# Adaptively normalised hybrid block: gated spatial mixing, state-space branch, feed-forward

A Trainium2 kernel in Tile, and a series of changes to it. Each change is traced through the code, then its result is given.

The kernel normalises and modulates 512 tokens of width 1024, keeps activations and weights as F32R high and low parts, and multiplies them with the three-matmul `mm3` (`mains` during start-up). Weights arrive through `weight`, which loads two entries ahead into "raw" tiles and splits them on Scalar and Vector or GpSimd. The state-space, spatial and modulation side work is queued with `later` and emitted by `tick` between projection blocks and halfway through them. PSUM is divided into five "mm" and three "sx" banks, and most SBUF tiles share the 43 slots of tag "b". Tile supplies semaphores and slots, while the `InOrder` wrappers keep the instructions of Tensor, Vector, Scalar and Sync in code order, those of the last three only during start-up.

## The inputs

The reference program's inputs, by name, type and shape:

~~~text
x: float32 [1, 512, 1024]
c: float32 [1, 1024]
w_mod: float32 [1, 1024, 6144]
b_mod: float32 [1, 6144]
w_in: float32 [1, 1024, 10272]
gm_norm_w: float32 [1, 1024]
gm_ws: float32 [1, 8, 128, 128]
gm_bs: float32 [1, 8, 128]
conv_w: float32 [1, 4, 4096]
conv_b: float32 [1, 4096]
dt_bias: float32 [1, 32]
a_log: float32 [1, 32]
d_skip: float32 [1, 32]
ssm_norm_w: float32 [1, 2048]
w_branch_gm: float32 [1, 1024, 1024]
w_branch_ssm: float32 [1, 2048, 1024]
w_out: float32 [1, 1024, 1024]
w_ff1: float32 [1, 1024, 4096]
w_ff2: float32 [1, 4096, 1024]
final_norm_w: float32 [1024]
~~~

## The kernel

This version passes the check below.

~~~python
from contextlib import ExitStack
import concourse.bass as bass
import concourse.tile as tile
from concourse import mybir
from concourse.masks import make_identity
from concourse._compat import with_exitstack
F32 = mybir.dt.float32
F32R = mybir.dt.float32r
AF = mybir.ActivationFunctionType
ALU = mybir.AluOpType
PSUM = bass.MemoryType.PSUM
DRAM = bass.MemoryType.DRAM
P = 128
S = 512
D = 1024
NT = S // P
KB = D // P
DFF = 4096
EPS = 1e-6
NH = 32
MASKED = -30000.0
OU, OV, OZ, OX, OB, OC, ODT, OGA, OGB = 0, 1024, 2048, 4096, 6144, 7168, 8192, 8224, 9248
AHEAD = 2
MOD_PE = 3
POOL_L = {("ga", 0), ("ga", 1), ("gm", 0), ("ga", 2), ("wo", 1, 0), ("wo", 1, 1), ("f1", 0, 0), ("f1", 0, 1)}
NB = 43
@with_exitstack
def hybrid_block(ctx: ExitStack, tc: tile.TileContext, x, c, w_mod, b_mod, w_in, gm_norm_w, gm_ws,
                 gm_bs, conv_w, conv_b, dt_bias, a_log, d_skip, ssm_norm_w, w_branch_gm,
                 w_branch_ssm, w_out, w_ff1, w_ff2, final_norm_w, out):
    nc = tc.nc
    pool = nc.gpsimd
    class InOrder:
        def __init__(self, eng, on):
            self.eng, self.on, self.last = eng, on, None
        def __getattr__(self, name):
            fn = getattr(self.eng, name)
            def call(*a, **k):
                r = fn(*a, **k)
                if self.on and self.last is not None:
                    tc.add_manual_dep(r.ins, self.last.name,
                                      mybir.DependencyInfo(mybir.DependencyClass.NoSync, mybir.DependencyReason.DATA),
                                      reason="order")
                self.last = r.ins
                return r
            return call
    pe, dve, act = InOrder(nc.tensor, True), InOrder(nc.vector, True), InOrder(nc.scalar, True)
    sp = InOrder(nc.sync, True)
    cst = ctx.enter_context(tc.tile_pool(name="cst", bufs=1))
    big = ctx.enter_context(tc.tile_pool(name="big", bufs=1))
    psp = ctx.enter_context(tc.tile_pool(name="psp", bufs=1, space=PSUM))
    drm = ctx.enter_context(tc.tile_pool(name="drm", bufs=1, space=DRAM))
    uid = [0]
    def nm(s):
        uid[0] += 1
        return f"{s}_{uid[0]}"
    def const(shape, name, dt=F32):
        return cst.tile(shape, dt, tag=name, name=name)
    def blk(name, dt=F32, n=512):
        return big.tile([P, n], dt, tag="b", name=nm(name), bufs=NB)
    def small(name, n):
        return big.tile([P, n], F32, tag="sm", name=nm(name), bufs=16)
    def wide(name):
        return big.tile([P, 1024], F32, tag="cr", name=nm(name), bufs=4)
    def rawt(name):
        return big.tile([P, 2048], F32, tag="raw", name=nm(name), bufs=3)
    def whl():
        H = big.tile([P, 1024], F32R, tag="wH", name=nm("wH"), bufs=4)
        L = big.tile([P, 1024], F32R, tag="wL", name=nm("wL"), bufs=4)
        return H, L
    def mm_bank():
        return psp.tile([P, 512], F32, tag="mm", name=nm("mm"), bufs=5)
    def sx_bank():
        return psp.tile([P, 512], F32, tag="sx", name=nm("sx"), bufs=3)
    def mul(o, a, b):
        dve.tensor_tensor(o, in0=a, in1=b, op=ALU.mult)
    def add(o, a, b):
        dve.tensor_tensor(o, in0=a, in1=b, op=ALU.add)
    def stt(o, a, s, b, op0, op1):
        dve.scalar_tensor_tensor(o, in0=a, scalar=s, in1=b, op0=op0, op1=op1)
    def low(L, src, H, eng=None):
        (eng or dve).tensor_tensor(L, in0=src, in1=H.bitcast(F32), op=ALU.subtract)
    def split(src, name):
        H, L = blk(name + "H", F32R), blk(name + "L", F32R)
        act.copy(H, src)
        low(L, src, H)
        return H, L
    mm, tr = pe.matmul, pe.transpose
    pend, unit = [], [0]
    def later(n, fn):
        pend.append((unit[0] + n, fn))
    def tick(n=0.5):
        unit[0] += n
        while True:
            due = [e for e in pend if e[0] <= unit[0]]
            if not due:
                break
            for e in due:
                pend.remove(e)
                e[1]()
    wreq, wpos, wdone = [], {}, {}
    wnext = [0]
    def want(key, views, shape):
        wpos[key] = len(wreq)
        wreq.append((key, views, shape))
    def emit_w(i, after=()):
        if after:
            with tc.issue_after(after[0]):
                return emit_w(i, after[1:])
        key, views, (nk, ncol) = wreq[i]
        leng = pool if key in POOL_L else dve
        raw = rawt("raw")
        rv = raw.rearrange("p (k n) -> p k n", k=nk)
        o = 0
        for v in views:
            n = v.shape[1]
            sp.dma_start(rv[:, :, o:o + n], v.rearrange("(k p) n -> p k n", p=P))
            o += n
        Hs, Ls = [], []
        for j in range(2):
            H, L = whl()
            act.copy(H, raw[:, j * 1024:(j + 1) * 1024])
            low(L, raw[:, j * 1024:(j + 1) * 1024], H, leng)
            Hs.append(H.rearrange("p (k n) -> p k n", n=ncol))
            Ls.append(L.rearrange("p (k n) -> p k n", n=ncol))
        wdone[key] = (Hs, Ls, nk // 2)
    def weight(key, *after):
        i = wpos[key]
        while wnext[0] < min(len(wreq), i + 1 + AHEAD):
            emit_w(wnext[0], after[:1] if wnext[0] == i else after)
            wnext[0] += 1
        Hs, Ls, h = wdone.pop(key)
        def get(k, a, b):
            return Hs[k // h][:, k % h, a:b], Ls[k // h][:, k % h, a:b]
        return get
    def mm3(ps, lh, ll, rh, rl, first, last):
        mm(ps, lhsT=lh, rhs=rh, start=first, stop=False)
        mm(ps, lhsT=lh, rhs=rl, start=False, stop=False)
        mm(ps, lhsT=ll, rhs=rh, start=False, stop=last)
    def projA(ps, w, col, actH, actL, nk=KB, k0=0, first=True, last=True, t0=0, t1=S, halfway=True):
        for k in range(nk):
            if k == 4 and halfway:
                tick()
            lh, ll = w(k, col, col + P)
            mm3(ps[:, t0:t1], lh, ll, actH[k0 + k][:, t0:t1], actL[k0 + k][:, t0:t1],
                first and k == 0, last and k == nk - 1)
    W = w_in[0]
    for h in range(2):
        want(("v1", h), [W[h * 512:(h + 1) * 512, OV + 512:OV + 1024]], (4, 512))
    for j in range(2):
        want(("u", j), [W[:, OU + j * 256:OU + (j + 1) * 256]], (8, 256))
    want(("u", 2), [W[:, OU + 512:OU + 640], W[:, ODT:ODT + P]], (8, 256))
    for kind, j in (("ga", 0), ("ga", 1), ("gm", 0), ("ga", 2), ("gm", 1), ("ga", 3), ("gm", 2), ("gm", 3)):
        if kind == "ga":
            want(("ga", j), [W[:, OGA + j * 256:OGA + (j + 1) * 256]], (8, 256))
        else:
            want(("gm", j), [w_branch_gm[0][:, j * 256:(j + 1) * 256]], (8, 256))
    for g in range(8):
        want(("bc", g), [W[:, OB + g * P:OB + (g + 1) * P], W[:, OC + g * P:OC + (g + 1) * P]], (8, 256))
        want(("xs", g), [W[:, OX + g * 256:OX + (g + 1) * 256]], (8, 256))
        want(("z", g), [W[:, OZ + g * 256:OZ + (g + 1) * 256]], (8, 256))
    for j in range(4):
        want(("gb", j), [W[:, OGB + j * 256:OGB + (j + 1) * 256]], (8, 256))
    for j in range(4):
        for h in (1, 0):
            want(("ssm", j, h), [w_branch_ssm[0][h * D:(h + 1) * D, j * 256:(j + 1) * 256]], (8, 256))
    for n in range(2):
        for h in range(2):
            want(("wo", n, h), [w_out[0][h * 512:(h + 1) * 512, n * 512:(n + 1) * 512]], (4, 512))
    for f in range(2):
        for j in range(8):
            c0 = f * 2048 + j * 256
            want(("f1", f, j), [w_ff1[0][:, c0:c0 + 256]], (8, 256))
        for n in range(2):
            for q in range(4):
                r0 = f * 2048 + q * 512
                want(("f2", f, n, q), [w_ff2[0][r0:r0 + 512, n * 512:(n + 1) * 512]], (4, 512))
    xt = [[blk("x"), blk("x")] for _ in range(NT)]
    def x_load(eng, t, j):
        eng.dma_start(xt[t][j], x[0, t * P:(t + 1) * P, j * 512:(j + 1) * 512])
    crow = const([KB, P], "crow")
    brow = const([16, P], "brow")
    pool.dma_start(brow, b_mod[0, 0:2 * D].rearrange("(r p) -> r p", p=P))
    def mod_load(k):
        raw = rawt("mod").rearrange("p (a k b) -> p a k b", k=8, a=2)
        for j in range(2):
            c0 = j * D + k * P
            sp.dma_start(raw[:, j], w_mod[0][:, c0:c0 + P].rearrange("(k p) n -> p k n", p=P))
        return raw
    C0 = OU + 640
    def start_load(k, eng=sp):
        raw = wide("w0")
        eng.dma_start(raw[:, 0:896], W[k * P:(k + 1) * P, C0:C0 + 896])
        return raw
    for t in (0, 1):
        for j in range(2):
            x_load(act, t, j)
    sp.dma_start(crow, c.rearrange("a (r p) -> (a r) p", p=P))
    modraw = [mod_load(0)]
    for t in (2, 3):
        for j in range(2):
            x_load(sp, t, j)
    ones = const([P, P], "ones")
    dve.memset(ones, 1.0)
    ident = const([P, P], "ident")
    make_identity(nc, ident)
    onesr = const([P, P], "onesr", F32R)
    dve.tensor_copy(onesr, ones)
    sel = const([P, P], "sel")
    pool.affine_select(out=sel, in_=ones, compare_op=ALU.is_ge, fill=0.0, base=-(P - 1),
                       pattern=[[0, P]], channel_multiplier=1)
    startraw = [start_load(0, pool)]
    for k in range(1, KB):
        modraw.append(mod_load(k))
        startraw.append(start_load(k))
    epsc = const([P, 1], "epsc")
    dve.memset(epsc, EPS)
    spinps = sx_bank()
    def spin(n, ps=spinps):
        for _ in range(n):
            mm(ps[:, 0:P], lhsT=ones, rhs=ones, start=True, stop=True)
    def rstd_of(ss, n):
        r = small("rstd", 1)
        act.activation(r, ss, AF.Sqrt, bias=epsc, scale=1.0 / n)
        r2 = small("rstd", 1)
        dve.reciprocal(r2, r)
        return r2
    def sqacc(dst, p):
        act.activation(blk("junk")[:, 0:p.shape[1]], p, AF.Square, accum_out=dst)
    def sumsq(parts):
        accs = small("acc", len(parts))
        for i, p in enumerate(parts):
            sqacc(accs[:, i:i + 1], p)
        ss = small("ss", 1)
        add(ss, accs[:, 0:1], accs[:, 1:2])
        return ss
    spin(5)
    cps = sx_bank()
    tr(out=cps[:, 0:KB], in_=crow, identity=ident[0:KB, 0:KB])
    cact = const([P, KB], "cact")
    act.activation(cact, cps[:, 0:KB], AF.Silu)
    act.activation(small("r", 1), epsc, AF.Sqrt)
    cact32 = const([P, KB, 32], "cact32")
    dve.tensor_copy(cact32, cact.unsqueeze(2).broadcast_to([P, KB, 32]))
    spin(4)
    tr(out=cps[:, 16:32], in_=brow, identity=ident[0:16, 0:16])
    bm = const([P, KB, 2], "bm")
    dve.tensor_copy(bm[:, :, 0], cps[:, 16:24])
    dve.tensor_scalar(bm[:, :, 1], in0=cps[:, 24:32], scalar1=1.0, scalar2=None, op0=ALU.add)
    mrows = {}
    mcol = {}
    def mod_rows(k):
        ps = sx_bank()
        for r in range(2):
            for j in range(4):
                kk = 4 * r + j
                mm(ps[32 * j:32 * (j + 1), 0:256], lhsT=cact32[:, kk, :], rhs=modraw[k][:, :, kk, :],
                   start=r == 0, stop=r == 1, tile_position=(0, 32 * j))
        mrows[k] = blk("mrow")[:, 0:256]
        dve.tensor_copy(mrows[k], ps[:, 0:256])
    def mod_cols(k):
        ps = sx_bank()
        for a in range(2):
            tr(out=ps[:, a * P:(a + 1) * P], in_=mrows[k][:, a * P:(a + 1) * P], identity=ident)
        m = small("mc", 2)
        dve.tensor_reduce(m, in_=ps[:, 0:256].rearrange("p (a j r) -> p a j r", a=2, r=32)[:, :, :, 0],
                          axis=mybir.AxisListType.X, op=ALU.add)
        mcol[k] = small("mc", 2)
        add(mcol[k], m, bm[:, k, :])
    accm = {}
    def mod_acc(k, j0, j1):
        if j0 == 0:
            accm[k] = blk("macc")[:, 0:256]
        a = accm[k].rearrange("p (a b) -> p a b", a=2)
        for j in range(j0, j1):
            if j == 0:
                dve.tensor_scalar(a, in0=modraw[k][:, :, j, :], scalar1=cact[:, 0:1], scalar2=None, op0=ALU.mult)
            else:
                stt(a, modraw[k][:, :, j, :], cact[:, j:j + 1], a, ALU.mult, ALU.add)
    def mod_sum(k):
        ps = sx_bank()
        for a in range(2):
            mm(ps[:, a:a + 1], lhsT=accm[k][:, a * P:(a + 1) * P], rhs=ones[:, 0:1], start=True, stop=True)
        return ps
    def wide_pair(name):
        pair = [big.tile([P, KB, S], F32R, tag=f"hh{i}", name=nm(name), bufs=1) for i in range(2)]
        return pair, [pair[0][:, k, :] for k in range(KB)], [pair[1][:, k, :] for k in range(KB)]
    _, hH, hL = wide_pair("h")
    wstart = {}
    def start_H(k):
        wstart[k] = whl()
        act.copy(wstart[k][0][:, 0:896], startraw[k][:, 0:896])
    def start_L(k):
        H, L = wstart[k]
        dve.tensor_tensor(L[:, 0:896], in0=startraw[k][:, 0:896], in1=H[:, 0:896].bitcast(F32), op=ALU.subtract)
    def xn_t(ps, k, t):
        tr(out=ps[:, t * P:(t + 1) * P], in_=xt[t][k // 4][:, (k % 4) * P:(k % 4 + 1) * P], identity=ident)
    tps = [mm_bank(), mm_bank()]
    xnT = [None] + [blk("xnT") for _ in range(KB - 1)]
    accx = [small("acc", 2) for _ in range(NT)]
    ssx = [small("ss", 1) for _ in range(NT)]
    sqx = [small("sq", 1) for _ in range(NT)]
    rs = [small("rstd", 1) for _ in range(NT)]
    def xstat(t, root=True):
        sqacc(accx[t][:, 0:1], xt[t][0])
        dve.scalar_tensor_tensor(blk("junk"), in0=xt[t][1], scalar=1.0, in1=xt[t][1], op0=ALU.mult, op1=ALU.mult,
                                 accum_out=accx[t][:, 1:2])
        if root:
            xroot(t)
    def xroot(t):
        add(ssx[t], accx[t][:, 0:1], accx[t][:, 1:2])
        act.activation(sqx[t], ssx[t], AF.Sqrt, bias=epsc, scale=1.0 / D)
    def xscale(eng, t, c0, c1):
        o = xt[t][c0 // 512]
        eng.tensor_scalar(o[:, c0 % 512:c0 % 512 + c1 - c0], in0=o[:, c0 % 512:c0 % 512 + c1 - c0], scalar1=rs[t],
                          scalar2=None, op0=ALU.mult)
    def xn(t):
        dve.reciprocal(rs[t], sqx[t])
        xscale(dve, t, 0, 256)
        xn_first(t)
    def xn_first(t):
        for k in range(2):
            o = k * 256 + t % 2 * P
            tr(out=tps[t // 2][:, o:o + P], in_=xt[t][0][:, k * P:(k + 1) * P], identity=ident)
    def mod_act(o, xk, k):
        act.activation(o, xk, AF.Identity, bias=mcol[k][:, 0:1], scale=mcol[k][:, 1:2])
    hf0 = blk("h")
    def act_first(i):
        mod_act(hH[0][:, 256 * i:256 * i + 256], tps[i][:, 0:256], 0)
    def low_first(i):
        c = slice(256 * i, 256 * i + 256)
        xk = tps[i][:, 0:256]
        dve.tensor_scalar(hf0[:, c], in0=xk, scalar1=mcol[0][:, 1:2], scalar2=mcol[0][:, 0:1], op0=ALU.mult,
                          op1=ALU.add)
        low(hL[0][:, c], hf0[:, c], hH[0][:, c])
    def second(i):
        act.copy(xnT[1][:, 256 * i:256 * i + 256], tps[i][:, 256:512])
    spin(10)
    xstat(0)
    xn(0)
    spin(8)
    xstat(1)
    xn(1)
    spin(2)
    mod_rows(0)
    start_H(0)
    spin(4)
    xstat(2, root=False)
    mod_cols(0)
    act_first(0)
    xroot(2)
    vps = [mm_bank() for _ in range(NT)]
    spin(4, vps[2])
    ups = [mm_bank(), sx_bank(), sx_bank()]
    def mains(k, i, banks):
        WH, WL = wstart[k]
        for b in banks:
            w, h = (WL if i == 2 else WH), (hL if i == 1 else hH)[k]
            if b < 4:
                ps, lhsT, rhs = vps[b], h[:, b * P:(b + 1) * P], w[:, 384:896]
            else:
                ps, lhsT, rhs = ups[b - 4], w[:, (b - 4) * P:(b - 3) * P], h
            mm(ps, lhsT=lhsT, rhs=rhs, start=k == 0 and i == 0, stop=k == KB - 1 and i == 1)
    A2, B5, B7 = (0, 1), (2, 3, 5, 6, 4), tuple(range(7))
    mains(0, 0, A2)
    xstat(3)
    xn(2)
    spin(4, vps[2])
    xn(3)
    start_L(0)
    second(0)
    act_first(1)
    mains(0, 0, B5)
    mains(0, 2, A2)
    low_first(0)
    low_first(1)
    second(1)
    mains(0, 2, B5[:2])
    for t in range(NT):
        act.mul(xt[t][1], xt[t][1], rs[t])
    for t in range(NT):
        xscale(dve, t, 256, 512)
    mod_rows(1)
    mains(0, 2, B5[2:])
    mains(0, 1, A2)
    mod_cols(1)
    start_H(1)
    start_L(1)
    hfs = {}
    pool_at = None
    def h_slice(k):
        mod_act(hH[k], xnT[k], k)
        hfs[k] = blk("h")
        if k != 6:
            mod_act(hfs[k], xnT[k], k)
            return pool_at
        at = pool.tensor_scalar(hfs[k], in0=xnT[k], scalar1=mcol[k][:, 1:2], scalar2=mcol[k][:, 0:1], op0=ALU.mult,
                                op1=ALU.add)
        return at.ins
    h_slice(1)
    low(hL[1], hfs[1], hH[1])
    tp = sx_bank()
    for t in range(NT):
        xn_t(tp, 2, t)
    act.copy(xnT[2], tp)
    mains(0, 1, B5)
    start_H(2)
    for k in range(1, KB - 1):
        more = k + 2 < KB
        on_pe = k + 1 < MOD_PE
        mains(k, 0, B7[:2])
        if more:
            tp = sx_bank()
            for t in range(NT):
                xn_t(tp, k + 2, t)
            act.copy(xnT[k + 2], tp)
        mains(k, 0, B7[2:])
        if not on_pe:
            mod_acc(k + 1, 5, KB)
        start_L(k + 1)
        if on_pe:
            mains(k, 2, B7[:2])
            mod_rows(k + 1)
            mains(k, 2, B7[2:])
            mod_cols(k + 1)
            mains(k, 1, B7)
        else:
            mains(k, 2, B7)
            ps = mod_sum(k + 1)
            mcol[k + 1] = small("mc", 2)
            add(mcol[k + 1], ps[:, 0:2], bm[:, k + 1, :])
            mains(k, 1, B7)
        pool_at = h_slice(k + 1)
        if more:
            start_H(k + 2)
            mod_acc(k + 2, 0, 5)
        low(hL[k + 1], hfs[k + 1], hH[k + 1])
    mains(KB - 1, 0, B7)
    for b in B7:
        mains(KB - 1, 2, (b,))
        mains(KB - 1, 1, (b,))
    dve.on = act.on = sp.on = False
    with tc.issue_after(pool_at):
        r1 = const([P, P], "r1")
        pool.memset(r1, 0.0)
        wsr = wide("wsr")
        pool.dma_start(wsr.rearrange("p (g j) -> p g j", j=P), gm_ws[0].rearrange("g i j -> i g j"))
        pool.dma_start(r1[0:8], gm_norm_w[0].rearrange("(r p) -> r p", p=P))
        pool.dma_start(r1[32:48], ssm_norm_w[0].rearrange("(r p) -> r p", p=P))
        pool.dma_start(r1[64:96], conv_b[0].rearrange("(r p) -> r p", p=P))
        r2 = const([P, P], "r2")
        pool.dma_start(r2, conv_w[0].rearrange("t (b p) -> (t b) p", p=P))
        dtb = const([NH, 1], "dtb")
        pool.dma_start(dtb, dt_bias.rearrange("l h -> h l"))
        nega = const([NH, 1], "nega")
        pool.dma_start(nega, a_log.rearrange("l h -> h l"))
        bsb = [blk("bsb"), blk("bsb")]
        for j in range(2):
            pool.dma_start(bsb[j].rearrange("p (g i) -> p g i", i=P),
                           gm_bs[0][4 * j:4 * j + 4].partition_broadcast(P))
        dall = const([P, NH], "dall")
        pool.dma_start(dall, d_skip[0].partition_broadcast(P))
        dcol = const([P, 16], "dcol")
        for j in range(2):
            pool.tensor_copy(dcol[j * 64:(j + 1) * 64, :], dall[j * 64:(j + 1) * 64, j::2])
    wv = [weight(("v1", 0), dve.last, act.last)]
    act.activation(small("r", 1), epsc, AF.Gelu_apprx_tanh)
    vt = []
    for t in range(NT):
        vt.append([blk("v"), None])
        act.activation(vt[t][0], vps[t], AF.Gelu_apprx_tanh)
    uT = [None] * 8
    for j in range(3):
        uT[5 + j] = blk("u")
        act.activation(uT[5 + j], ups[j], AF.Gelu_apprx_tanh)
    vps = [mm_bank() for _ in range(NT)]
    for h in range(2):
        w = weight(("v1", h)) if h else wv[0]
        for k in range(4):
            wh, wl = w(k, 0, 512)
            kk = 4 * h + k
            for t in range(NT):
                mm3(vps[t], hH[kk][:, t * P:(t + 1) * P], hL[kk][:, t * P:(t + 1) * P], wh, wl,
                    kk == 0, kk == KB - 1)
    for t in range(NT):
        vt[t][1] = blk("v")
        act.activation(vt[t][1], vps[t], AF.Gelu_apprx_tanh)
    def v_norm():
        for t in range(NT):
            r = rstd_of(sumsq(vt[t]), D)
            for j in range(2):
                dve.tensor_scalar(vt[t][j], in0=vt[t][j], scalar1=r, scalar2=None, op0=ALU.mult)
    later(0, v_norm)
    tick()
    cols = const([P, 96], "cols")
    wcol = const([P, P], "wcol")
    wsT = []
    def vectors():
        cps = sx_bank()
        tr(out=cps[:, 0:P], in_=r1, identity=ident)
        tr(out=cps[:, P:2 * P], in_=r2, identity=ident)
        dve.tensor_copy(cols, cps[:, 0:96])
        dve.tensor_copy(wcol, cps[:, P:2 * P])
        for j in range(2):
            ps = sx_bank()
            for g in range(4):
                tr(out=ps[:, g * P:(g + 1) * P], in_=wsr[:, (4 * j + g) * P:(4 * j + g + 1) * P],
                             identity=ident)
            wsT.append(blk("wsT"))
            dve.tensor_copy(wsT[j], ps)
    w3 = wsr.rearrange("p (g j) -> p g j", j=P)
    pool.affine_select(out=w3, in_=w3, compare_op=ALU.is_ge, fill=0.0, base=0, pattern=[[0, 8], [-1, P]],
                       channel_multiplier=1)
    grow = drm.tile([4, D], F32, name="grow")
    def small_row(name):
        return blk(name)[0:1, :]
    def mod2(q):
        which, half = divmod(q, 2)
        c0 = (2 + which) * D + half * 512
        acc = [blk("acc"), blk("acc")]
        for j2 in range(2):
            raw = rawt("mod2").rearrange("p (k n) -> p k n", k=4)
            sp.dma_start(raw, w_mod[0][j2 * 512:(j2 + 1) * 512, c0:c0 + 512].rearrange("(k p) n -> p k n", p=P))
            for j in range(4):
                kk = j2 * 4 + j
                a = acc[j % 2]
                if kk < 2:
                    dve.tensor_scalar(a, in0=raw[:, j], scalar1=cact[:, kk:kk + 1], scalar2=None, op0=ALU.mult)
                else:
                    stt(a, raw[:, j], cact[:, kk:kk + 1], a, ALU.mult, ALU.add)
        pool.tensor_tensor(acc[0], in0=acc[0], in1=acc[1], op=ALU.add)
        br = small_row("br")
        sp.dma_start(br, b_mod[0:1, c0:c0 + 512])
        def finish():
            H, L = split(acc[0], "m2")
            later(3, lambda: rows(H, L))
        def rows(H, L):
            ps = sx_bank()
            mm(ps, lhsT=onesr, rhs=H, start=True, stop=False)
            mm(ps, lhsT=onesr, rhs=L, start=False, stop=True)
            stt(br, ps[0:1, :], 1.0 if which == 2 else 0.0, br, ALU.add, ALU.add)
            sp.dma_start(grow[which:which + 1, half * 512:(half + 1) * 512], br)
        later(3, finish)
    yaH, yaL = [None] * 8, [None] * 8
    def spatial(g):
        ps = sx_bank()
        for n in range(NT):
            mm(ps[:, n * P:(n + 1) * P], lhsT=vt[n][g // 4][:, (g % 4) * P:(g % 4 + 1) * P],
                      rhs=wsT[g // 4][:, (g % 4) * P:(g % 4 + 1) * P], start=True, stop=True)
        y = blk("ya")
        bs = bsb[g // 4][:, (g % 4) * P:(g % 4 + 1) * P].unsqueeze(1).broadcast_to([P, NT, P])
        stt(y.rearrange("p (n i) -> p n i", i=P), ps.rearrange("p (n i) -> p n i", i=P), cols[:, g:g + 1],
            bs, ALU.mult, ALU.add)
        mul(y, y, uT[g])
        yaH[g], yaL[g] = blk("yaH", F32R), blk("yaL", F32R)
        act.copy(yaH[g], y)
        low(yaL[g], y, yaH[g], pool)
    dtr = const([NH, S], "dtr")
    later(2, vectors)
    for i, g in enumerate((5, 6, 7, 0, 1, 2, 3, 4)):
        later(3 + i // 2, lambda g=g: spatial(g))
    for j in range(3):
        w = weight(("u", j))
        for b in range(2):
            ps = mm_bank()
            projA(ps, w, b * P, hH, hL)
            if 2 * j + b < 5:
                uT[2 * j + b] = blk("u")
                act.activation(uT[2 * j + b], ps, AF.Gelu_apprx_tanh)
            else:
                dve.tensor_scalar(dtr, in0=ps[0:NH, :], scalar1=dtb, scalar2=None, op0=ALU.add)
            tick()
    cumd = drm.tile([NH, S], F32, name="cumd")
    ecumd = drm.tile([NH, S], F32, name="ecumd")
    cumt, dtt = const([P, NT, NH], "cumt"), const([P, NT, NH], "dtt")
    wend, elast = const([P, NT, NH], "wend"), const([P, NT, NH], "elast")
    def dt_phase():
        e = blk("e")[0:NH]
        ab = act.activation(e, dtr, AF.Abs).ins
        with tc.issue_after(ab):
            act.activation(nega, nega, AF.Exp)
        dve.tensor_scalar(nega, in0=nega, scalar1=-1.0, scalar2=None, op0=ALU.mult)
        act.activation(e, e, AF.Exp, scale=-1.0)
        q = blk("q")[0:NH]
        dve.tensor_scalar(q, in0=e, scalar1=2.0, scalar2=None, op0=ALU.add)
        dve.reciprocal(q, q)
        s = blk("s")[0:NH]
        mul(s, e, q)
        mul(q, s, s)
        dve.tensor_scalar(e, in0=q, scalar1=1.0 / 15.0, scalar2=None, op0=ALU.mult)
        for m in (13, 11, 9, 7, 5, 3):
            stt(e, e, 1.0 / m, q, ALU.add, ALU.mult)
        stt(e, e, 1.0, s, ALU.add, ALU.mult)
        dve.tensor_scalar(e, in0=e, scalar1=2.0, scalar2=None, op0=ALU.mult)
        dt = blk("dt")[0:NH]
        stt(dt, dtr, 0.0, e, ALU.max, ALU.add)
        dve.tensor_scalar(s, in0=dt, scalar1=nega, scalar2=None, op0=ALU.mult)
        keep = blk("keep")[0:NH]
        dve.memset(keep, 1.0)
        dve.memset(keep.rearrange("p (n i) -> p n i", i=P)[:, :, 0:1], 0.0)
        cum = blk("cum")[0:NH]
        dve.tensor_tensor_scan(cum, keep, s, 0.0, ALU.mult, ALU.add)
        act.activation(e, cum, AF.Exp)
        sp.dma_start(cumd, cum)
        sp.dma_start(ecumd, e)
        def to_tok():
            ps = sx_bank()
            for n in range(NT):
                tr(out=ps[:, n * NH:(n + 1) * NH], in_=cum[:, n * P:(n + 1) * P],
                             identity=ident[0:NH, 0:NH])
                tr(out=ps[:, P + n * NH:P + (n + 1) * NH], in_=dt[:, n * P:(n + 1) * P],
                             identity=ident[0:NH, 0:NH])
            dve.tensor_copy(cumt, ps[:, 0:P].rearrange("p (n h) -> p n h", h=NH))
            dve.tensor_copy(dtt, ps[:, P:2 * P].rearrange("p (n h) -> p n h", h=NH))
        def lasts():
            lps = sx_bank()
            mm(lps[:, 0:P], lhsT=sel, rhs=cumt.rearrange("p n h -> p (n h)"), start=True, stop=True)
            lv = lps[:, 0:P].rearrange("p (n h) -> p n h", h=NH)
            dve.tensor_tensor(wend, in0=lv, in1=cumt, op=ALU.subtract)
            act.activation(wend, wend, AF.Exp)
            act.activation(elast, lv, AF.Exp)
        later(5, to_tok)
        later(7, lasts)
    later(1, dt_phase)
    pa = [None] * 8
    ga = {}
    nmod = [0]
    for kind, j in (("ga", 0), ("ga", 1), ("gm", 0), ("ga", 2), ("gm", 1), ("ga", 3), ("gm", 2), ("gm", 3)):
        w = weight((kind, j))
        for b in range(2):
            m = 2 * j + b
            ps = mm_bank()
            if kind == "ga":
                projA(ps, w, b * P, hH, hL)
                ga[m] = blk("ga")
                act.activation(ga[m], ps, AF.Sigmoid)
            else:
                projA(ps, w, b * P, yaH, yaL)
                pa[m] = ga[m]
                mul(ga[m], ps, ga[m])
            if b == 0:
                mod2(nmod[0])
                nmod[0] += 1
            tick()
    def conv(ps, ch):
        o = blk("cv")
        act.activation(o, ps, AF.Identity, bias=cols[:, 64 + ch:65 + ch], scale=wcol[:, 96 + ch:97 + ch])
        for s in (1, 2, 3):
            i = (3 - s) * 32 + ch
            stt(o[:, s:], ps[:, :S - s], wcol[:, i:i + 1], o[:, s:], ALU.mult, ALU.add)
        act.activation(o, o, AF.Silu)
        return o
    yb = []
    decay = {}
    def decays(g):
        dec, ecum = [], []
        for b in range(2):
            h0 = 4 * g + 2 * b
            cr = wide("cum")
            sp.dma_start(cr.rearrange("p (h i) -> p h i", h=2), cumd[h0:h0 + 2, :].partition_broadcast(P))
            dec.append(cr)
            ec = big.tile([P, S], F32, tag="ec", name=nm("ec"), bufs=3)
            for j in range(2):
                sp.dma_start(ec[j * 64:(j + 1) * 64, :], ecumd[h0 + j, :].partition_broadcast(64))
            ecum.append(ec)
        for b in range(2):
            h0 = 4 * g + 2 * b
            cv = dec[b].rearrange("p (h n i) -> p h n i", h=2, i=P)
            ct = cumt[:, :, h0:h0 + 2].rearrange("p n h -> p h n").unsqueeze(3).broadcast_to([P, 2, NT, P])
            pool.tensor_tensor(cv, in0=cv, in1=ct, op=ALU.subtract)
            c3 = dec[b].rearrange("p (m i) -> p m i", i=P)
            pool.affine_select(out=c3, in_=c3, compare_op=ALU.is_ge, fill=MASKED, base=0,
                               pattern=[[0, 8], [1, P]], channel_multiplier=-1)
            act.activation(dec[b], dec[b], AF.Exp)
        decay[g] = (dec, ecum)
    def ssd_group(g):
        dec, ecum = decay.pop(g)
        st_ = {}
        def b_tok():
            ps = sx_bank()
            for n in range(3):
                tr(out=ps[:, n * P:(n + 1) * P], in_=st_["B"][:, n * P:(n + 1) * P], identity=ident)
            st_["bt"] = blk("btok")[:, 0:384]
            act.copy(st_["bt"], ps[:, 0:384])
        def scores():
            BT, CT = st_["B"], st_["C"]
            ps = sx_bank()
            for n in range(NT):
                mm(ps[:, n * P:(n + 1) * P], lhsT=BT[:, n * P:(n + 1) * P], rhs=CT[:, n * P:(n + 1) * P],
                          start=True, stop=True)
            for b in range(2):
                v = dec[b].rearrange("p (h i) -> p h i", h=2)
                mul(v, ps.unsqueeze(1).broadcast_to([P, 2, S]), v)
        def x_tok(b):
            h0 = 4 * g + 2 * b
            xs = st_["x", b]
            tp = sx_bank()
            for n in range(NT):
                tr(out=tp[:, n * P:(n + 1) * P], in_=xs[:, n * P:(n + 1) * P], identity=ident)
            xd, xw = blk("xd"), blk("xw")[:, 0:384]
            mul(xd.rearrange("p (n h d) -> p n h d", n=NT, h=2), tp.rearrange("p (n h d) -> p n h d", n=NT, h=2),
                dtt[:, :, h0:h0 + 2].unsqueeze(3).broadcast_to([P, NT, 2, 64]))
            pool.tensor_tensor(xw.rearrange("p (n h d) -> p n h d", n=3, h=2),
                               in0=xd[:, 0:384].rearrange("p (n h d) -> p n h d", n=3, h=2),
                               in1=wend[:, 0:3, h0:h0 + 2].unsqueeze(3).broadcast_to([P, 3, 2, 64]), op=ALU.mult)
            st_["xd", b], st_["xw", b] = xd, xw
        def states(b):
            h0 = 4 * g + 2 * b
            us = sx_bank()
            for n in range(3):
                mm(us[:, n * P:(n + 1) * P], lhsT=st_["bt"][:, n * P:(n + 1) * P],
                          rhs=st_["xw", b][:, n * P:(n + 1) * P], start=True, stop=True)
            st = blk("st")[:, 0:384]
            dve.tensor_copy(st[:, 0:P], us[:, 0:P])
            for n in (1, 2):
                for j in range(2):
                    o = n * P + j * 64
                    stt(st[:, o:o + 64], st[:, o - P:o - P + 64], elast[:, n, h0 + j:h0 + j + 1], us[:, o:o + 64],
                        ALU.mult, ALU.add)
            st_["s", b] = st
        def intra(b):
            ia = sx_bank()
            for n in range(NT):
                for j in range(2):
                    mm(ia[j * 64:(j + 1) * 64, n * P:(n + 1) * P],
                              lhsT=st_["xd", b][:, n * P + j * 64:n * P + (j + 1) * 64],
                              rhs=dec[b][:, j * S + n * P:j * S + (n + 1) * P], start=True, stop=True)
            y = st_["x", b]
            k = 2 * g + b
            stt(y, y, dcol[:, k:k + 1], ia, ALU.mult, ALU.add)
        def inter(b):
            it = sx_bank()
            for n in range(1, NT):
                mm(it[:, n * P:(n + 1) * P], lhsT=st_["s", b][:, (n - 1) * P:n * P],
                          rhs=st_["C"][:, n * P:(n + 1) * P], start=True, stop=True)
            y, e = st_["x", b], ecum[b]
            mul(e[:, P:], it[:, P:], e[:, P:])
            pool.tensor_tensor(y[:, P:], in0=y[:, P:], in1=e[:, P:], op=ALU.add)
            mul(y, y, st_["z", b])
            sq = st_["z", b]
            act.activation(sq, y, AF.Square)
            if b:
                pool.tensor_tensor(sq, in0=sq, in1=st_["z", 0], op=ALU.add)
                st_["q"] = split(sq, "sq")
        def norm():
            H, L = st_["q"]
            ps = sx_bank()
            mm(ps, lhsT=onesr, rhs=H, start=True, stop=False)
            mm(ps, lhsT=onesr, rhs=L, start=False, stop=True)
            ri = st_["z", 0]
            act.activation(ri, ps, AF.Sqrt, bias=epsc, scale=1.0 / 256)
            dve.reciprocal(ri, ri)
            for b in range(2):
                y = st_["x", b]
                stt(y, y, cols[:, 32 + 2 * g + b:33 + 2 * g + b], ri, ALU.mult, ALU.mult)
                yb.append(y)
        w = weight(("bc", g))
        for b in range(2):
            ps = mm_bank()
            projA(ps, w, b * P, hH, hL)
            st_["BC"[b]] = conv(ps, 16 + 8 * b + g)
            tick()
        w = weight(("xs", g))
        for b in range(2):
            ps = mm_bank()
            projA(ps, w, b * P, hH, hL)
            st_["x", b] = conv(ps, 2 * g + b)
            later(1, [b_tok, scores][b])
            later(2.5, lambda b=b: x_tok(b))
            tick()
        if g + 1 < 8:
            decays(g + 1)
        w = weight(("z", g))
        for b in range(2):
            ps = mm_bank()
            projA(ps, w, b * P, hH, hL)
            st_["z", b] = blk("zs")
            act.activation(st_["z", b], ps, AF.Silu)
            later(2.5, lambda b=b: states(b))
            later(3, lambda b=b: intra(b))
            later(4, lambda b=b: inter(b))
            tick()
        later(5.5, norm)
    decays(0)
    for g in range(8):
        ssd_group(g)
    ybH, ybL = [None] * 16, [None] * 16
    def yb_split(i):
        ybH[i], ybL[i] = split(yb[i], "yb")
    for i in range(4):
        later(1.5 + i, lambda i=i: yb_split(8 + i))
    for i in range(4):
        later(5.5 + i / 2, lambda i=i: yb_split(12 + i))
    gb = []
    for j in range(4):
        w = weight(("gb", j))
        for b in range(2):
            ps = mm_bank()
            projA(ps, w, b * P, hH, hL)
            gb.append(blk("gb"))
            sig = act.activation(gb[-1], ps, AF.Sigmoid).ins
            tick()
    assert not pend
    with tc.issue_after(sig):
        act.activation(small("r", 1), epsc, AF.Sqrt)
    _, y0H, y0L = wide_pair("y")
    for i in range(8):
        act.copy(y0H[i], yb[i])
        low(y0L[i], yb[i], y0H[i])
    ybH[0:8], ybL[0:8] = y0H, y0L
    mH, mL = [], []
    for j in range(4):
        pss = [mm_bank(), mm_bank()]
        for h in (1, 0):
            w = weight(("ssm", j, h))
            for b in range(2):
                projA(pss[b], w, b * P, ybH, ybL, k0=8 * h, first=h == 1, last=h == 0)
        for b in range(2):
            m = 2 * j + b
            mul(gb[m], pss[b], gb[m])
            add(gb[m], gb[m], pa[m])
            H, L = split(gb[m], "mx")
            mH.append(H)
            mL.append(L)
    x1 = [[None, None] for _ in range(NT)]
    xr = []
    for t in range(NT):
        xr.append(wide("xr"))
        sp.dma_start(xr[t], x[0, t * P:(t + 1) * P, :])
        x1[t] = [xr[t][:, 0:512], xr[t][:, 512:1024]]
    def rowload(src, name):
        o = [blk(name), blk(name)]
        for n in range(2):
            sp.dma_start(o[n], src[n * 512:(n + 1) * 512].partition_broadcast(P))
        return o
    g1row = rowload(grow[0], "g1")
    ss2 = const([P, NT, 2], "ss2")
    sh2row, sc2row = rowload(grow[1], "sh2"), rowload(grow[2], "sc2")
    (h2Hw, h2Lw), h2H, h2L = wide_pair("h2")
    def resid1(t, n, ps):
        q = blk("r1")
        mul(q, ps, g1row[n])
        add(x1[t][n], x1[t][n], q)
        sqacc(ss2[:, t, n:n + 1], x1[t][n])
    def norm2(t):
        ss = small("ss", 1)
        add(ss, ss2[:, t, 0:1], ss2[:, t, 1:2])
        r = rstd_of(ss, D)
        xn = [blk("xn2"), blk("xn2")]
        for n in range(2):
            stt(xn[n], x1[t][n], r, sc2row[n], ALU.mult, ALU.mult)
            (dve if n or t == 3 else pool).tensor_tensor(xn[n], in0=xn[n], in1=sh2row[n], op=ALU.add)
        return xn
    def to_h2(t, xn):
        tsl = slice(t * P, (t + 1) * P)
        for n in range(2):
            ps = sx_bank()
            for j in range(4):
                tr(out=ps[:, j * P:(j + 1) * P], in_=xn[n][:, j * P:(j + 1) * P], identity=ident)
            o = (slice(None), slice(4 * n, 4 * n + 4), tsl)
            pv = ps.rearrange("p (k i) -> p k i", i=P)
            act.copy(h2Hw[o], pv)
            dve.tensor_tensor(h2Lw[o], in0=pv, in1=h2Hw[o].bitcast(F32), op=ALU.subtract)
    def wo_mm(ps, ws, k, t):
        wh, wl = ws[k // 4](k % 4, 0, 512)
        mm3(ps, mH[k][:, t * P:(t + 1) * P], mL[k][:, t * P:(t + 1) * P], wh, wl, k == 0, k == KB - 1)
    ws = [weight(("wo", 0, h)) for h in range(2)]
    pss = [mm_bank(), mm_bank(), mm_bank(), sx_bank()]
    for k in range(KB):
        for t in range(NT):
            wo_mm(pss[t], ws, k, t)
    for t in range(NT):
        resid1(t, 0, pss[t])
    ws = [weight(("wo", 1, h)) for h in range(2)]
    xns = {}
    for t in range(NT):
        ps = mm_bank()
        for k in range(KB):
            wo_mm(ps, ws, k, t)
            if k == 1 and t > 1:
                to_h2(t - 2, xns[t - 2])
        resid1(t, 1, ps)
        xns[t] = norm2(t)
    g2row = rowload(grow[3], "g2")
    fss = const([P, NT, 3], "fss")
    def hidden(ps):
        r = blk("r")
        act.activation(r, ps, AF.Relu)
        mul(r, r, r)
        H, L = split(r, "a")
        aH.append(H)
        aL.append(L)
    xf = [[None, None] for _ in range(NT)]
    def resid2(t, n, ps, last, c0=0, c1=512):
        q = blk("r2")[:, c0:c1]
        xs = x1[t][n][:, c0:c1]
        mul(q, ps[:, c0:c1], g2row[n][:, c0:c1])
        add(xs, xs, q)
        if last:
            i = n + (c0 > 0)
            sqacc(fss[:, t, i:i + 1], xs)
            if c0 == 0:
                xf[t][n] = blk("xf")
            mul(xf[t][n][:, c0:c1], xs, fnw[n][:, c0:c1])
    def finish(t, parts):
        ss = small("ss", 1)
        add(ss, fss[:, t, 0:1], fss[:, t, 1:2])
        if parts > 2:
            add(ss, ss, fss[:, t, 2:3])
        r = rstd_of(ss, D)
        act.mul(xf[t][0], xf[t][0], r)
        dve.tensor_scalar(xf[t][1], in0=xf[t][1], scalar1=r, scalar2=None, op0=ALU.mult)
        for n, q in ((1, sp), (0, act)):
            q.dma_start(out[0, t * P:(t + 1) * P, n * 512:(n + 1) * 512], xf[t][n])
    for f in range(2):
        aH, aL = [], []
        j0 = 0
        if f == 0:
            ws = [weight(("f1", f, j)) for j in range(2)]
            pss = [mm_bank() for _ in range(4)]
            for t0 in (0, 256):
                for i in range(4):
                    projA(pss[i], ws[i // 2], (i % 2) * P, h2H, h2L, t0=t0, t1=t0 + 256)
                    if t0 == 0 and i < 2:
                        to_h2(2 + i, xns[2 + i])
                    if t0:
                        hidden(pss[i])
            j0 = 2
        for j in range(j0, 8):
            w = weight(("f1", f, j))
            for b in range(2):
                ps = mm_bank()
                projA(ps, w, b * P, h2H, h2L)
                hidden(ps)
        if f == 1:
            fnw = rowload(final_norm_w, "fnw")
        for n in range(2):
            pss = [mm_bank() for _ in range(NT)] if n == 0 else [mm_bank()] + [sx_bank() for _ in range(3)]
            lastn = f == 1 and n == 1
            if lastn:
                pss.append(mm_bank())
            for qp in range(2):
                ws = [weight(("f2", f, n, 2 * qp)), weight(("f2", f, n, 2 * qp + 1))]
                tail = lastn and qp == 1
                parts = [(t, t, 0, 512) for t in range(NT)]
                if lastn:
                    parts = parts[:3] + [(3, 3, 0, 256), (3, 4, 256, 512)]
                steps = [(k, p) for p in parts for k in range(8)] if tail else \
                    [(k, p) for k in range(8) for p in parts]
                for k, (t, i, c0, c1) in steps:
                    wh, wl = ws[k // 4](k % 4, c0, c1)
                    kk = 8 * qp + k
                    mm3(pss[i][:, c0:c1], aH[kk][:, t * P:(t + 1) * P], aL[kk][:, t * P:(t + 1) * P], wh, wl,
                        kk == 0, kk == 15)
                    if tail and k == 7:
                        resid2(t, n, pss[i], True, c0, c1)
                        if c1 == 512:
                            finish(t, 2 if c0 == 0 else 3)
            if not lastn:
                for t in range(NT):
                    resid2(t, n, pss[t], f == 1)
_INS = ['x', 'c', 'w_mod', 'b_mod', 'w_in', 'gm_norm_w', 'gm_ws', 'gm_bs', 'conv_w', 'conv_b', 'dt_bias',
        'a_log', 'd_skip', 'ssm_norm_w', 'w_branch_gm', 'w_branch_ssm', 'w_out', 'w_ff1', 'w_ff2', 'final_norm_w']
_OUTS = [((1, 512, 1024), 'float32')]
def kernel(**inputs):
    import numpy as _np
    import concourse.bacc as _bacc
    import concourse.tile as _tile
    from concourse import mybir as _mybir
    from concourse.bass_utils import run_bass_kernel_spmd as _run
    nc = _bacc.Bacc("TRN2", target_bir_lowering=False, num_devices=1)
    arrays, args = {}, []
    for name in _INS:
        a = _np.ascontiguousarray(inputs[name])
        arrays[f"in_{name}_dram"] = a
        args.append(nc.dram_tensor(f"in_{name}_dram", a.shape, _mybir.dt.from_np(a.dtype), kind="ExternalInput").ap())
    for i, (shape, dtype) in enumerate(_OUTS):
        dt = _mybir.dt.from_np(_np.dtype(dtype))
        args.append(nc.dram_tensor(f"out_{i}_dram", shape, dt, kind="ExternalOutput").ap())
    with _tile.TileContext(nc) as tc:
        hybrid_block(tc, *args)
    r = _run(nc, [arrays], core_ids=[0])
    got = tuple(r.results[0][f"out_{i}_dram"] for i in range(len(_OUTS)))
    return got[0]
~~~

## The check

Each version is built for the chip and then run in the instruction-level simulator with its race detector on. The run must end, and the outputs must be finite and agree with the reference within bounds. A version can fail by a data race (a PSUM bank conflict among them), a semaphore race, a deadlock, NaN or inf, wrong values, a read of memory that it has not written, or a refusal by the build. The simulator fills memory that was never written with NaN and refuses most reads of bytes that still belong to an earlier tile. Tile gives a tile its slot at its first write; tiles of one tag take their slots in the order in which the code first writes them, while other ready work may be reordered; a deadlock over slots is found when the kernel is built.

## Change 1, to the kernel above

~~~diff
--- before.py
+++ after.py
@@ -512,35 +512,38 @@
     pool.affine_select(out=w3, in_=w3, compare_op=ALU.is_ge, fill=0.0, base=0, pattern=[[0, 8], [-1, P]],
                        channel_multiplier=1)
     grow = drm.tile([4, D], F32, name="grow")
-    def small_row(name):
-        return blk(name)[0:1, :]
+    plus1 = const([P, 2], "plus1")
+    pool.memset(plus1, 0.0)
+    pool.memset(plus1[0:64, 1:2], 1.0)
     def mod2(q):
         which, half = divmod(q, 2)
         c0 = (2 + which) * D + half * 512
-        acc = [blk("acc"), blk("acc")]
+        acc = blk("acc")
         for j2 in range(2):
             raw = rawt("mod2").rearrange("p (k n) -> p k n", k=4)
             sp.dma_start(raw, w_mod[0][j2 * 512:(j2 + 1) * 512, c0:c0 + 512].rearrange("(k p) n -> p k n", p=P))
             for j in range(4):
                 kk = j2 * 4 + j
-                a = acc[j % 2]
-                if kk < 2:
-                    dve.tensor_scalar(a, in0=raw[:, j], scalar1=cact[:, kk:kk + 1], scalar2=None, op0=ALU.mult)
+                if kk == 0:
+                    dve.tensor_scalar(acc, in0=raw[:, j], scalar1=cact[:, kk:kk + 1], scalar2=None, op0=ALU.mult)
                 else:
-                    stt(a, raw[:, j], cact[:, kk:kk + 1], a, ALU.mult, ALU.add)
-        pool.tensor_tensor(acc[0], in0=acc[0], in1=acc[1], op=ALU.add)
-        br = small_row("br")
-        sp.dma_start(br, b_mod[0:1, c0:c0 + 512])
-        def finish():
-            H, L = split(acc[0], "m2")
-            later(3, lambda: rows(H, L))
-        def rows(H, L):
-            ps = sx_bank()
-            mm(ps, lhsT=onesr, rhs=H, start=True, stop=False)
-            mm(ps, lhsT=onesr, rhs=L, start=False, stop=True)
-            stt(br, ps[0:1, :], 1.0 if which == 2 else 0.0, br, ALU.add, ALU.add)
-            sp.dma_start(grow[which:which + 1, half * 512:(half + 1) * 512], br)
-        later(3, finish)
+                    stt(acc, raw[:, j], cact[:, kk:kk + 1], acc, ALU.mult, ALU.add)
+        m2acc.append(acc)
+        if q % 4 == 3:
+            later(3, lambda: rows(q // 4, m2acc[q - 3:]))
+    m2acc = []
+    def rows(b, accs):
+        br = blk("br")
+        ps = sx_bank()
+        for j in range(4):
+            c0 = 2 * D + (4 * b + j) * 512
+            sp.dma_start(br[32 * j:32 * (j + 1)], b_mod[0, c0:c0 + 512].partition_broadcast(32))
+            mm(ps[32 * j:32 * (j + 1), :], lhsT=ones[:, 0:32], rhs=accs[j], start=True, stop=True,
+               tile_position=(0, 32 * j))
+        stt(br, ps, plus1[:, b:b + 1], br, ALU.add, ALU.add)
+        for j in range(4):
+            which, half = divmod(4 * b + j, 2)
+            sp.dma_start(grow[which:which + 1, half * 512:(half + 1) * 512], br[32 * j:32 * j + 1])
     yaH, yaL = [None] * 8, [None] * 8
     def spatial(g):
         ps = sx_bank()
~~~

The change gives mod2 one accumulator per call and has a new rows turn four of them into one bank with column-tiled ones matmuls, adding bias and plus1 before the stores to grow. Two things are to be checked: whether each 32-partition group of ps, br and plus1 matches its grow row and half, and whether the tiles in m2acc keep their "b" slots until rows without blocking later tiles.

In `rows`, group `j` of block `b` loads `b_mod` from `2 * D + (4 * b + j) * 512` into `br[32 * j:32 * (j + 1)]`. With q = 4b + j this equals `(2 + which) * D + half * 512`, the offset `mod2` used for that accumulator. `lhsT=ones[:, 0:32]` sums all 128 partitions of `accs[j]` into the same 32 rows of `ps`. The Trainium skill's page "PSUM — Partial Sum Buffer" confines a start flag's clearing to the quadrants written, so four groups share the bank. Column 1 of `plus1` is 1.0 on partitions 0 to 63, which are q = 4 and 5, `which` 2; column 0 is zero. Each store takes row 32j to its own `which` and `half`.

The lambda slices `m2acc` when it fires, 3 units after q = 3. A weight spans 2 units, so `mod2(4)` has appended, yet indices 0 to 3 are unchanged and five accumulators are live. Even if all 16 `yaH`/`yaL`, 8 `ga`, 6 `dt_phase` tiles and `br` were live with them, that would be 36 of 43 slots. No tile therefore has to wait for the slot of an accumulator that `rows` has still to read.

Verdict: it passes the check.

Result: the version passed the check.

## Change 2, to the kernel above

~~~diff
--- before.py
+++ after.py
@@ -21,7 +21,7 @@
 MASKED = -30000.0
 OU, OV, OZ, OX, OB, OC, ODT, OGA, OGB = 0, 1024, 2048, 4096, 6144, 7168, 8192, 8224, 9248
 AHEAD = 2
-MOD_PE = 3
+MOD_PE = 2
 POOL_L = {("ga", 0), ("ga", 1), ("gm", 0), ("ga", 2), ("wo", 1, 0), ("wo", 1, 1), ("f1", 0, 0), ("f1", 0, 1)}
 NB = 43
 @with_exitstack
@@ -256,12 +256,13 @@
                 kk = 4 * r + j
                 mm(ps[32 * j:32 * (j + 1), 0:256], lhsT=cact32[:, kk, :], rhs=modraw[k][:, :, kk, :],
                    start=r == 0, stop=r == 1, tile_position=(0, 32 * j))
-        mrows[k] = blk("mrow")[:, 0:256]
-        dve.tensor_copy(mrows[k], ps[:, 0:256])
+        mrows[k] = (blk("mrow")[:, 0:256], ps)
+    def mod_copy(k):
+        dve.tensor_copy(mrows[k][0], mrows[k][1][:, 0:256])
     def mod_cols(k):
         ps = sx_bank()
         for a in range(2):
-            tr(out=ps[:, a * P:(a + 1) * P], in_=mrows[k][:, a * P:(a + 1) * P], identity=ident)
+            tr(out=ps[:, a * P:(a + 1) * P], in_=mrows[k][0][:, a * P:(a + 1) * P], identity=ident)
         m = small("mc", 2)
         dve.tensor_reduce(m, in_=ps[:, 0:256].rearrange("p (a j r) -> p a j r", a=2, r=32)[:, :, :, 0],
                           axis=mybir.AxisListType.X, op=ALU.add)
@@ -301,12 +302,10 @@
     ssx = [small("ss", 1) for _ in range(NT)]
     sqx = [small("sq", 1) for _ in range(NT)]
     rs = [small("rstd", 1) for _ in range(NT)]
-    def xstat(t, root=True):
+    def xstat(t):
         sqacc(accx[t][:, 0:1], xt[t][0])
         dve.scalar_tensor_tensor(blk("junk"), in0=xt[t][1], scalar=1.0, in1=xt[t][1], op0=ALU.mult, op1=ALU.mult,
                                  accum_out=accx[t][:, 1:2])
-        if root:
-            xroot(t)
     def xroot(t):
         add(ssx[t], accx[t][:, 0:1], accx[t][:, 1:2])
         act.activation(sqx[t], ssx[t], AF.Sqrt, bias=epsc, scale=1.0 / D)
@@ -325,8 +324,6 @@
     def mod_act(o, xk, k):
         act.activation(o, xk, AF.Identity, bias=mcol[k][:, 0:1], scale=mcol[k][:, 1:2])
     hf0 = blk("h")
-    def act_first(i):
-        mod_act(hH[0][:, 256 * i:256 * i + 256], tps[i][:, 0:256], 0)
     def low_first(i):
         c = slice(256 * i, 256 * i + 256)
         xk = tps[i][:, 0:256]
@@ -337,20 +334,26 @@
         act.copy(xnT[1][:, 256 * i:256 * i + 256], tps[i][:, 256:512])
     spin(10)
     xstat(0)
+    xroot(0)
     xn(0)
     spin(8)
     xstat(1)
+    xroot(1)
+    mod_rows(0)
     xn(1)
-    spin(2)
-    mod_rows(0)
     start_H(0)
-    spin(4)
-    xstat(2, root=False)
+    xstat(2)
+    xstat(3)
+    xroot(2)
+    mod_copy(0)
+    xn(2)
     mod_cols(0)
-    act_first(0)
-    xroot(2)
+    xroot(3)
+    xn(3)
+    mod_act(hH[0][:, 0:256], tps[0][:, 0:256], 0)
+    mod_act(hH[0][:, 256:512], tps[1][:, 0:256], 0)
+    start_L(0)
     vps = [mm_bank() for _ in range(NT)]
-    spin(4, vps[2])
     ups = [mm_bank(), sx_bank(), sx_bank()]
     def mains(k, i, banks):
         WH, WL = wstart[k]
@@ -361,28 +364,25 @@
             else:
                 ps, lhsT, rhs = ups[b - 4], w[:, (b - 4) * P:(b - 3) * P], h
             mm(ps, lhsT=lhsT, rhs=rhs, start=k == 0 and i == 0, stop=k == KB - 1 and i == 1)
-    A2, B5, B7 = (0, 1), (2, 3, 5, 6, 4), tuple(range(7))
-    mains(0, 0, A2)
-    xstat(3)
-    xn(2)
-    spin(4, vps[2])
-    xn(3)
-    start_L(0)
+    B7 = tuple(range(7))
+    first = (2, 3, 0, 1, 5, 6, 4)
+    mains(0, 0, first[:2])
     second(0)
-    act_first(1)
-    mains(0, 0, B5)
-    mains(0, 2, A2)
     low_first(0)
+    second(1)
     low_first(1)
-    second(1)
-    mains(0, 2, B5[:2])
+    mains(0, 0, first[2:])
     for t in range(NT):
         act.mul(xt[t][1], xt[t][1], rs[t])
     for t in range(NT):
         xscale(dve, t, 256, 512)
     mod_rows(1)
-    mains(0, 2, B5[2:])
-    mains(0, 1, A2)
+    mod_copy(1)
+    mains(0, 2, first[:4])
+    tp = sx_bank()
+    for t in range(NT):
+        xn_t(tp, 2, t)
+    mains(0, 2, first[4:])
     mod_cols(1)
     start_H(1)
     start_L(1)
@@ -398,12 +398,10 @@
                                 op1=ALU.add)
         return at.ins
     h_slice(1)
+    act.copy(xnT[2], tp)
+    mod_acc(2, 0, 5)
     low(hL[1], hfs[1], hH[1])
-    tp = sx_bank()
-    for t in range(NT):
-        xn_t(tp, 2, t)
-    act.copy(xnT[2], tp)
-    mains(0, 1, B5)
+    mains(0, 1, first)
     start_H(2)
     for k in range(1, KB - 1):
         more = k + 2 < KB
@@ -421,6 +419,7 @@
         if on_pe:
             mains(k, 2, B7[:2])
             mod_rows(k + 1)
+            mod_copy(k + 1)
             mains(k, 2, B7[2:])
             mod_cols(k + 1)
             mains(k, 1, B7)
~~~

The change reorders the start-up phase, splits mod_copy from mod_rows, lowers MOD_PE to 2, and transposes xnT[2]'s source into tp before mod_cols(1), copying it out after h_slice(1). Two things are to be checked: whether mod_cols(1) can obtain an "sx" slot while tp and ups hold theirs, and whether vps and ups[0], written in the order of first, get "mm" slots as tps is released.

Tag "sx" has 3 slots. `mains(0, 0, first[2:])` first writes banks 5 and 6, so `ups[1]` and `ups[2]` hold two slots until the Gelu activations that follow the last `mains`. `mod_rows(1)` uses the third and `mod_copy(1)` ends it; `tp` then takes it for four transposes. `mod_cols(1)` comes next and wants a bank of its own: 2 + 1 + 1 against 3.

The only reader of `tp` is `act.copy(xnT[2], tp)`, placed after `h_slice(1)`. `act` is an `InOrder` that is still on, so the copy stays behind `mod_act(hH[k], xnT[k], k)`, which reads `mcol[1]`. That value comes from the `add` in `mod_cols(1)`, behind its transposes into the missing bank. The transposes wait for `tp`, `tp` for the copy, the copy for `h_slice(1)`, and `h_slice(1)` for the transposes.

For "mm", `tps`, `vps[2]`, `vps[3]` and `vps[0]` fill 5 slots. All readers of `tps` precede `mains(0, 0, first[2:])`, so `vps[1]` and `ups[0]` can follow. The "sx" circle alone stops the kernel.

Verdict: it deadlocks.

Result: the version deadlocked.

~~~text
DeadlockException: Deadlock detected!
Tile sx_81_322 (needed by I-323, InstMatmult from kernel.py::39) is waiting for a slot of tag 'sx' of pool 'psp' (bufs=3); all of that tag's slots are held by sx_76_276, sx_77_277, sx_80_314.
Tile mod_19_122 (needed by I-123, InstDMACopy from kernel.py::39) is waiting for a slot of tag 'raw' of pool 'big' (bufs=3); all of that tag's slots are held by mod_13_107, mod_15_112, mod_17_117.
If the tiles on a line above must be live at the same time, raise bufs= for their tag or give some of them another tag.
  line 979, in kernel: with _tile.TileContext(nc) as tc:
~~~

## Change 3, to the kernel above

~~~diff
--- before.py
+++ after.py
@@ -21,7 +21,7 @@
 MASKED = -30000.0
 OU, OV, OZ, OX, OB, OC, ODT, OGA, OGB = 0, 1024, 2048, 4096, 6144, 7168, 8192, 8224, 9248
 AHEAD = 2
-MOD_PE = 3
+MOD_PE = 2
 POOL_L = {("ga", 0), ("ga", 1), ("gm", 0), ("ga", 2), ("wo", 1, 0), ("wo", 1, 1), ("f1", 0, 0), ("f1", 0, 1)}
 NB = 43
 @with_exitstack
@@ -256,12 +256,13 @@
                 kk = 4 * r + j
                 mm(ps[32 * j:32 * (j + 1), 0:256], lhsT=cact32[:, kk, :], rhs=modraw[k][:, :, kk, :],
                    start=r == 0, stop=r == 1, tile_position=(0, 32 * j))
-        mrows[k] = blk("mrow")[:, 0:256]
-        dve.tensor_copy(mrows[k], ps[:, 0:256])
+        mrows[k] = (blk("mrow")[:, 0:256], ps)
+    def mod_copy(k):
+        dve.tensor_copy(mrows[k][0], mrows[k][1][:, 0:256])
     def mod_cols(k):
         ps = sx_bank()
         for a in range(2):
-            tr(out=ps[:, a * P:(a + 1) * P], in_=mrows[k][:, a * P:(a + 1) * P], identity=ident)
+            tr(out=ps[:, a * P:(a + 1) * P], in_=mrows[k][0][:, a * P:(a + 1) * P], identity=ident)
         m = small("mc", 2)
         dve.tensor_reduce(m, in_=ps[:, 0:256].rearrange("p (a j r) -> p a j r", a=2, r=32)[:, :, :, 0],
                           axis=mybir.AxisListType.X, op=ALU.add)
@@ -301,12 +302,10 @@
     ssx = [small("ss", 1) for _ in range(NT)]
     sqx = [small("sq", 1) for _ in range(NT)]
     rs = [small("rstd", 1) for _ in range(NT)]
-    def xstat(t, root=True):
+    def xstat(t):
         sqacc(accx[t][:, 0:1], xt[t][0])
         dve.scalar_tensor_tensor(blk("junk"), in0=xt[t][1], scalar=1.0, in1=xt[t][1], op0=ALU.mult, op1=ALU.mult,
                                  accum_out=accx[t][:, 1:2])
-        if root:
-            xroot(t)
     def xroot(t):
         add(ssx[t], accx[t][:, 0:1], accx[t][:, 1:2])
         act.activation(sqx[t], ssx[t], AF.Sqrt, bias=epsc, scale=1.0 / D)
@@ -325,8 +324,6 @@
     def mod_act(o, xk, k):
         act.activation(o, xk, AF.Identity, bias=mcol[k][:, 0:1], scale=mcol[k][:, 1:2])
     hf0 = blk("h")
-    def act_first(i):
-        mod_act(hH[0][:, 256 * i:256 * i + 256], tps[i][:, 0:256], 0)
     def low_first(i):
         c = slice(256 * i, 256 * i + 256)
         xk = tps[i][:, 0:256]
@@ -337,20 +334,26 @@
         act.copy(xnT[1][:, 256 * i:256 * i + 256], tps[i][:, 256:512])
     spin(10)
     xstat(0)
+    xroot(0)
     xn(0)
     spin(8)
     xstat(1)
+    xroot(1)
+    mod_rows(0)
     xn(1)
-    spin(2)
-    mod_rows(0)
     start_H(0)
-    spin(4)
-    xstat(2, root=False)
+    xstat(2)
+    xstat(3)
+    xroot(2)
+    mod_copy(0)
+    xn(2)
     mod_cols(0)
-    act_first(0)
-    xroot(2)
+    xroot(3)
+    xn(3)
+    mod_act(hH[0][:, 0:256], tps[0][:, 0:256], 0)
+    mod_act(hH[0][:, 256:512], tps[1][:, 0:256], 0)
+    start_L(0)
     vps = [mm_bank() for _ in range(NT)]
-    spin(4, vps[2])
     ups = [mm_bank(), sx_bank(), sx_bank()]
     def mains(k, i, banks):
         WH, WL = wstart[k]
@@ -361,28 +364,26 @@
             else:
                 ps, lhsT, rhs = ups[b - 4], w[:, (b - 4) * P:(b - 3) * P], h
             mm(ps, lhsT=lhsT, rhs=rhs, start=k == 0 and i == 0, stop=k == KB - 1 and i == 1)
-    A2, B5, B7 = (0, 1), (2, 3, 5, 6, 4), tuple(range(7))
-    mains(0, 0, A2)
-    xstat(3)
-    xn(2)
-    spin(4, vps[2])
-    xn(3)
-    start_L(0)
+    B7 = tuple(range(7))
+    first = (2, 3, 0, 1, 5, 6, 4)
+    mains(0, 0, first[:2])
     second(0)
-    act_first(1)
-    mains(0, 0, B5)
-    mains(0, 2, A2)
     low_first(0)
+    second(1)
     low_first(1)
-    second(1)
-    mains(0, 2, B5[:2])
+    mains(0, 0, first[2:])
     for t in range(NT):
         act.mul(xt[t][1], xt[t][1], rs[t])
     for t in range(NT):
         xscale(dve, t, 256, 512)
     mod_rows(1)
-    mains(0, 2, B5[2:])
-    mains(0, 1, A2)
+    mod_copy(1)
+    mains(0, 2, first[:4])
+    tp = sx_bank()
+    for t in range(NT):
+        xn_t(tp, 2, t)
+    act.copy(xnT[2], tp)
+    mains(0, 2, first[4:])
     mod_cols(1)
     start_H(1)
     start_L(1)
@@ -398,12 +399,9 @@
                                 op1=ALU.add)
         return at.ins
     h_slice(1)
+    mod_acc(2, 0, 5)
     low(hL[1], hfs[1], hH[1])
-    tp = sx_bank()
-    for t in range(NT):
-        xn_t(tp, 2, t)
-    act.copy(xnT[2], tp)
-    mains(0, 1, B5)
+    mains(0, 1, first)
     start_H(2)
     for k in range(1, KB - 1):
         more = k + 2 < KB
@@ -421,6 +419,7 @@
         if on_pe:
             mains(k, 2, B7[:2])
             mod_rows(k + 1)
+            mod_copy(k + 1)
             mains(k, 2, B7[2:])
             mod_cols(k + 1)
             mains(k, 1, B7)
~~~

The change reorders the start-up phase, splits mod_copy from mod_rows, lowers MOD_PE to 2, and fills tp and copies it to xnT[2] ahead of mod_cols(1). Two things are to be checked: whether the "sx" slots beside ups suffice for mod_rows(1), tp and mod_cols(1) in turn, and whether accm[2] receives all eight terms before mod_sum(2) reads it.

`ups[1]` and `ups[2]` take two of the three "sx" slots in `mains(0, 0, first[2:])`, which leaves one. `mod_rows(1)` fills it, and `mod_copy(1)`, its only reader, follows at once on Vector and needs nothing but those matmuls, a "b" slot, of which most are still unused, and earlier Vector work. `tp` comes next; its transposes read columns 256 to 383 of `xt[t][0]`, already scaled by `xscale(dve, t, 256, 512)`. Its only reader, `act.copy(xnT[2], tp)`, stands before `mod_cols(1)` and before `h_slice(1)` in Scalar order, so it does not need `mcol[1]`. The slot is then free for `mod_cols(1)`, whose `tensor_reduce` ends it before the loop's first `tp`. The "mm" slots suffice too: every reader of `tps` precedes `mains(0, 0, first[2:])`, so `vps[1]` and `ups[0]` can take its two slots.

`mod_acc(2, 0, 5)` creates `accm[2]` and adds terms j = 0 to 4. In the pass k = 1, `on_pe` is 2 < 2, false, so `mod_acc(k + 1, 5, KB)` adds j = 5, 6 and 7, eight in all. `mod_sum(k + 1)` is emitted later in that pass and reads the tile these Vector instructions wrote, a dependency Tile tracks. `mcol[2]` thus gets the complete sum plus `bm[:, 2, :]`.

Verdict: it passes the check.

Result: the version passed the check.

## Change 4, on top of change 3

~~~diff
--- before.py
+++ after.py
@@ -21,7 +21,7 @@
 MASKED = -30000.0
 OU, OV, OZ, OX, OB, OC, ODT, OGA, OGB = 0, 1024, 2048, 4096, 6144, 7168, 8192, 8224, 9248
 AHEAD = 2
-MOD_PE = 2
+MOD_PE = 3
 POOL_L = {("ga", 0), ("ga", 1), ("gm", 0), ("ga", 2), ("wo", 1, 0), ("wo", 1, 1), ("f1", 0, 0), ("f1", 0, 1)}
 NB = 43
 @with_exitstack
~~~

The change raises MOD_PE from 2 to 3, so the k = 1 pass obtains mcol[2] through mod_rows, mod_copy and mod_cols, while the earlier mod_acc(2, 0, 5) call stays. Two things are to be checked: whether the partial sum in accm[2] stays out of mcol[2] and gives back its "b" slot, and whether mod_rows(2) and mod_cols(2) can each obtain an "sx" slot beside ups.

With `MOD_PE` at 3, the pass k = 1 has `on_pe` 2 < 3, true. It skips `mod_acc(k + 1, 5, KB)` and `mod_sum(k + 1)`, so `accm[2]` receives five terms and has no reader outside its own updates. Its last accessor is the Vector instruction for j = 4, after which its "b" slot is free. `mcol[2]` is assigned in `mod_cols(2)`: `mod_rows(2)` puts two terms in each of four 32-row groups, the reduce adds the four, and `bm[:, 2, :]` is added, so all eight terms enter once. At k = 2, 3 < 3 is false, and `accm[3]` gets its j = 0 to 4 and 5 to 7 as in the version it starts from.

`ups` holds two of three "sx" slots, and the third serves in turn. `tp` ends with `act.copy(xnT[k + 2], tp)`, which follows `h_slice(1)` and `start_H(2)` and needs no `mcol[2]`. The bank of `mod_rows(2)` ends with `mod_copy(k + 1)`, emitted before `mod_cols(2)`, whose own bank ends with `tensor_reduce`. Each reader depends only on earlier work, so every request is met.

Verdict: it passes the check.

Result: the version passed the check.
